# A change to a kernel

A Trainium2 kernel in raw Bass. Each change is traced through the code before it is run; then its result is given, and at the end why.

## The inputs

From the reference program:

~~~python
D_MODEL = 1024
BATCH = 1
SEQ = 256
DEPTH = 2
GRID_W = 64
CTX_LEN = 256
EPS = 1e-6
M_HEADS = 4
M_DH = D_MODEL // M_HEADS
M_WIDTH = M_HEADS * M_DH
M_CHUNK = 128
A_HEADS = 8
A_DH = D_MODEL // (2 * A_HEADS)
A_WIDTH = A_HEADS * 2 * A_DH
Q_BLOCK = 128
ROPE_BASE = 10000.0
H_WIDTH = D_MODEL
H_EMB = 33
H_FFN = 64
H_DECAY_MIN_PCT = 0.3
H_DECAY_MAX_PCT = 1.5
SHORT_CONV = 3
N_EXPERTS = 32
N_GROUPS = 4
TOPK_GROUPS = 1
TOP_K = 2
D_EXPERT = 512
MOE_BLOCK = 128
IN_SPLITS = (M_WIDTH, M_WIDTH, M_WIDTH, M_WIDTH, 4 * M_HEADS,
             A_WIDTH, A_WIDTH, A_WIDTH,
             H_WIDTH, H_WIDTH, H_WIDTH,
             3 * D_MODEL)
D_IN = sum(IN_SPLITS)
kernel_name = 'hybrid_mlstm_diffattn_hyena_moe_dit'
~~~

The reference program's inputs, by name, type and shape:

~~~text
x: float32 [1, 256, 1024]
c: float32 [1, 1024]
ctx: float32 [1, 256, 1024]
c_ctx: float32 [1024]
mod_w: float32 [2, 1024, 6144]
mod_b: float32 [2, 6144]
norm1_g: float32 [2, 1024]
norm2_g: float32 [2, 1024]
w_in: float32 [2, 1024, 13328]
merge_b: float32 [2, 3072]
m_conv_w: float32 [2, 3, 2048]
m_conv_b: float32 [2, 2048]
m_gate_b: float32 [2, 16]
m_norm_g: float32 [2, 256]
a_qnorm_g: float32 [2, 64]
a_knorm_g: float32 [2, 64]
a_lambda: float32 [2, 4, 64]
a_subln_g: float32 [2, 128]
h_conv_w: float32 [2, 3, 3072]
h_conv_b: float32 [2, 3072]
h_ffn_w1: float32 [2, 33, 64]
h_ffn_b1: float32 [2, 64]
h_ffn_w2: float32 [2, 64, 64]
h_ffn_b2: float32 [2, 64]
h_ffn_w3: float32 [2, 64, 2048]
h_freq: float32 [2, 64]
h_decay: float32 [2, 2048]
h_bias: float32 [2, 1024]
w_br_m: float32 [2, 1024, 1024]
w_br_a: float32 [2, 1024, 1024]
w_br_h: float32 [2, 1024, 1024]
w_out: float32 [2, 1024, 1024]
router_w: float32 [1024, 32]
router_b: float32 [32]
e_w1: float32 [2, 32, 1024, 512]
e_w3: float32 [2, 32, 1024, 512]
e_w2: float32 [2, 32, 512, 1024]
~~~

## The kernel

This version passes the check below. Parts that the changes do not touch are left out, as marked.

~~~python
import math
from contextlib import ExitStack, contextmanager
import numpy as np
import concourse.bass as bass
from concourse import mybir
P = 128
D = 1024
KC = D // P
SEQ = 256
NTOK = 2 * SEQ
DEPTH = 2
EPS = 1e-6
M_HEADS, M_DH = 4, 256
A_HEADS, A_DH = 8, 64
N_EXP, N_GRP, D_EXP, TOP_K = 32, 4, 512, 2
# ... lines 16 to 28 left out
AX = mybir.AxisListType
# ... lines 30 to 36 left out
SH1, SC1, G1, SH2, SC2, G2 = (8 * i for i in range(6))
# ... lines 38 to 62 left out
        self.rounded, self.split, self.done = (nc.alloc_semaphore(f"{name}_{what}") for what in ("rounded", "split", "done"))
# ... lines 64 to 73 left out
    def __init__(self, eng, sem, base=0):
        self.eng, self.sem, self.base, self.n = eng, sem, base, 0
# ... lines 76 to 82 left out
        self.A = A
LEFT, PARITY = [], [0]
@contextmanager
def stage(nc, *names):
    PARITY[0] = 1 - PARITY[0]
    sems = [nc.alloc_semaphore(f"{name}_{PARITY[0]}") for name in names]
    yield sems
    for s in LEFT:
        nc.release_semaphore(s)
    LEFT[:] = sems
def clear_left(sp):
    for s in LEFT:
        sp.sem_clear(s)
def keep_busy(pe, K, bank, n):
    for _ in range(n):
# ... lines 98 to 100 left out
        last = pe.matmul(out, lhs(k), rhs(k), start=(k == 0), stop=(k == n - 1))
    return last
def halves(K, hi_kib, lo_kib, n, chunks):
    shape = lambda a: a.rearrange("p (k t) -> p k t", k=chunks)
# ... lines 105 to 107 left out
def remainder(v, lo, raw, hi):
    return v.tensor_tensor(lo, raw, hi.bitcast(F32), ALU.subtract)
def split_accumulate(pe, out, lhs, rhs, n, before=None):
# ... lines 111 to 116 left out
        last = pe.matmul(out, l_hi, r_lo, start=False, stop=(k == n - 1))
# ... lines 118 to 144 left out
    t0, ns = spans(l)
# ... lines 146 to 148 left out
    w_hi, w_lo = gate_weights(K, branch, s)
# ... lines 150 to 152 left out
        last = pe.matmul(out, w_hi[:, k, :], K.Hlo[:, k, t0:], start=False, stop=(k == KC - 1))
# ... lines 154 to 181 left out
    for dst, src in filter_consts(K, 0)[2:4]:
        K.first.issue(act, 9, dst, src)
def load_first(sp, K):
    for dst, src in filter_consts(K, 0)[:2]:
        K.first.issue(sp, 12, dst, src)
    K.first.issue(sp, 5, K.X[:, :, :], K.A["xT"])
    for dst, src in filter_consts(K, 0)[4:6]:
# ... lines 189 to 191 left out
    for dst, src in ((K.modb, K.A["d_modb"]), (K.ident, K.A["d_ident"])):
# ... lines 193 to 199 left out
    for dst, src in constants:
        K.first.issue(sp, 6, dst, src)
def filter_consts(K, l):
    A = K.A
# ... lines 204 to 209 left out
    first = l == 0
# ... lines 211 to 217 left out
        zT, w1, w2, neg_t, _, delta, _ = (dst for dst, _ in filter_consts(K, l))
# ... lines 219 to 236 left out
        cT, th = (K.f(kib, KC * 2).rearrange("p (k s) -> p k s", s=2) for kib in (163, 163.25))
        sil = K.f(164, KC * 2 * COPIES).rearrange("p (k n) -> p k n", k=KC)
        rows = K.f(166, 512)
        two_pi_lo = 2 * math.pi - two_pi_hi
        K.mix_ahead = following = Ahead(nc, f"hyena{l}")
# ... lines 242 to 526 left out
    t0, ns = spans(l)
    nt = ns * SEQ
# ... lines 529 to 537 left out
        K.merge_ahead = ahead = Ahead(nc, f"merge{l}2")
# ... lines 539 to 602 left out
            def turn(u, s):
                pe.wait_ge(z_ready, u + 1)
                pe.wait_ge(z_copied, u)
                for q in range(2 * ns):
                    last = pe.transpose(turned[:, q * P:q * P + P], z[s][:, q * P:q * P + P], K.ident)
                last.then_inc(z_turned, 1)
# ... lines 609 to 801 left out
    t0, ns = spans(l)
    nt = ns * SEQ
# ... lines 804 to 811 left out
        K.mix_ahead = following = Ahead(nc, f"mix{l}{branch}")
# ... lines 813 to 820 left out
        y_hi, y_lo = halves(K, *{2: (164, 180), 1: (132, 148), 0: (128, 144)}[branch], KC * NTOK, KC)
        th = [K.f((104 if branch else 194) + 2 * s, nt) for s in range(2)]
        bank = lambda s, j: gate_bank(branch, s) + j
# ... lines 824 to 1025 left out
def stage_out(nc, K, l):
    t0, ns = spans(l)
    nt = ns * SEQ
    with stage(nc, "tile_in0", "tile_in1", "projected", "added", "squared", "summed", "w_rounded", "w_split", "y_rounded",
               "y_split") as (tile_in0, tile_in1, projected, added, squared, summed, w_rounded, w_split, y_rounded,
# ... lines 1031 to 1034 left out
        W = [halves(K, 168, 176, KC * 256, KC), halves(K, 88, 96, KC * 256, KC)]
        weights_of = lambda u: W[u % 2] if u else first_out(K)
        y_hi, y_lo = halves(K, 48, 152, KC * NTOK, KC)
        @block.sync
        def _(sp):
            def load(u, s):
                sp.dma_start(*out_tile(K, l, u, s)).then_inc(tile_in[s], 16)
            prefetch(sp, KC // 2, load, lambda u: sp.wait_ge(w_split, u + 1), K.early, tile_in)
            sp.wait_ge(projected, 2)
            sp.wait_ge(y_split, KC)
            for dst, src in moe_consts(K, l):
                K.early.issue(sp, 3, dst, src)
            for n, (dst, src) in enumerate(expert_tiles(K, l, 0, 0)):
                K.early.issue(sp, n // 2, dst, src)
            clear_left(sp)
# ... lines 1050 to 1116 left out
def stage_attention(nc, K, l):
    t0, ns = spans(l)
    nt = ns * SEQ
# ... lines 1120 to 1126 left out
    with stage(nc, *names) as (consts_in, tile_in0, tile_in1, lam_step, lam_sum, q_projected, k_projected, v_projected,
# ... lines 1128 to 1132 left out
        K.merge_ahead = ahead = Ahead(nc, f"merge{l}1")
        values_ahead = K.mix_ahead
        W = [halves(K, 160 + 8 * j, 164 + 8 * j, KC * P, KC) for j in range(3)]
# ... lines 1136 to 1156 left out
        def _(sp):
            sp.dma_start(rope, K.A["d_rope"]).then_inc(consts_in, 16)
            def load(u, s):
                sp.dma_start(*attention_tile(K, l, u, s)).then_inc(tile_in[s], 16)
            prefetch(sp, KC, load, lambda u: sp.wait_ge(w_split, u * 3 + 3), K.early, tile_in)
            for s in range(2):
                sp.wait_ge(w_split, (KC - 2 + s) * 3 + 3)
                K.early.issue(sp, s, *merge_tile(K, l, 1, s, s))
            sp.wait_ge(consts_in, 16)
            clear_left(sp)
# ... lines 1167 to 1216 left out
            def turn(u, n):
                pe.wait_ge(weighted, u * nq + n + 1)
                pe.wait_ge(copied, u * nq + n)
                for b in range(qtiles[n][1] // P):
                    last = pe.transpose(K.ps[:, 6, b * P:b * P + P], w[n % 2][:, b * P:b * P + P], K.ident)
                last.then_inc(turned, 1)
# ... lines 1223 to 1448 left out
def stage_mlstm(nc, K, l):
    t0, ns = spans(l)
    nt = ns * SEQ
# ... lines 1452 to 1457 left out
    with stage(nc, *names) as (raw_in0, raw_in1, w_rounded, w_split, qk_projected, centred, tapped, tanhed, qk_ready, v_projected,
# ... lines 1459 to 1469 left out
        first = [t0, t0, 0, 0]
        th = K.f(194, NTOK)
        V = K.f(127, 4 * 257).rearrange("p (t d) -> p t d", t=4)
        U = [K.f(105 + 2 * i, NTOK) for i in range(2)]
        W = [K.f(109 + 8 * i, 4 * NTOK).rearrange("p (b t) -> p b t", b=4) for i in range(2)]
        den = K.f(125, 16)
        K.merge_ahead = ahead = Ahead(nc, f"merge{l}0")
# ... lines 1477 to 1479 left out
        B, A, M, E, zero = (a[0:36, :] for a in (B_all, A_all, M_all, E_all, zero_all))
# ... lines 1481 to 1484 left out
        junk = K.f(126, 256)
# ... lines 1486 to 1488 left out
        parts = [(b, t0 if b < 2 else SEQ) for b in range(4)]
# ... lines 1490 to 1584 left out
            def turn(h):
                pe.wait_ge(scaled, h * NT + NT)
                pe.wait_ge(tapped, min(h + 2, LAST) * 4 + 2)
                pe.wait_ge(unit_out, 2 * h)
                for c in range(2):
                    for i, t in enumerate(tiles):
                        last = pe.transpose(K.ps[:, turn_bank(h) + c, i * P:i * P + P], K.hs[:, t, h, c * P:c * P + P], K.ident)
                    last.then_inc(turned, 1)
# ... lines 1593 to 1888 left out
def expert_tiles(K, l, e, s):
    up = lambda kib: K.f(kib, KC * D_EXP).rearrange("p (k f) -> p k f", k=KC)
    down = lambda kib: K.f(kib, 4 * D).rearrange("p (f d) -> p f d", f=4)
    places = (up(104 + 48 * s), up(120 + 48 * s), down(136 + 48 * s))
    return [(dst, K.A[w][l, bass.ds(e, 1)].rearrange("a p (k f) -> p (a k) f", k=k))
            for dst, w, k in zip(places, ("e_w1", "e_w3", "e_w2"), (KC, KC, 4))]
def stage_moe(nc, K, l):
    t0, ns = spans(l)
    nt = ns * SEQ
    T = nt // P
    A = TOP_K * nt
    SC = A // P
    S = SLOT // 2
    HF = D_EXP // 2
    OVER_STEP = 4
    over_steps = -(-((A - 1) // (S + 1)) // OVER_STEP)
    n_over = over_steps * OVER_STEP
    names = ("rooted", "scaled", "normed", "v_normed", "h_split", "slots_ready", "rows_made", "rows_copied", "diags", "w_ready", "pt_ready", "y_rounded", "y_split", "consts_in", "logits", "logits_copied", "logits_turned", "exped", "routed", "counted", "h_turned",
             "h_copied", "onehot", "gathered", "sorted_", "starts_turned", "starts_ready",
# ... lines 1908 to 1920 stand in the diff
        xg = [K.f(16 + 2 * s, KC * S).rearrange("p (k t) -> p k t", k=KC) for s in range(2)]
        th = [K.f(20 + s, HF) for s in range(2)]
        part, g = K.f(22, HF), K.f(23, HF)
        gT = [K.f(24 + s, HF).rearrange("p (j h t) -> p j h t", j=2, h=2) for s in range(2)]
        y = [K.f(26 + 2 * s, D // 2) for s in range(2)]
        xs = K.f(32 if l == 0 else 41, KC * (A + SLOT)).rearrange("p (k t) -> p k t", k=KC)
        ys = K.f(68, KC * (A + SLOT)).rearrange("p (k t) -> p k t", k=KC)
        dest = K.route[:, 0:2 * T].rearrange("p (t j) -> p t j", j=2)
        wsel = K.route[:, 8:8 + 2 * T].rearrange("p (t j) -> p t j", j=2)
        ints = K.ints
        START, EXPERT, OVER_E, OVER_S, OVER_N = 0, 40, 80, 96, 112
# ... lines 1932 to 1946 left out
        def load_up(sp, e, s, i):
            sp.dma_start(*expert_tiles(K, l, e, s)[i]).then_inc(up_in[s][i], 16)
        def load_down(sp, e, s):
            sp.dma_start(*expert_tiles(K, l, e, s)[2]).then_inc(w2_in[s], 16)
# ... lines 1951 to 1976 left out
        with nc.Block() as block:
# ... lines 1978 to 1988 left out
            place = lambda n: (n % T, slice(n // T * 512, n // T * 512 + 512))
# ... lines 1990 to 1993 left out
            cnt, cum, start, nb, cumb, ovr, le, zero32 = (K.f(late + 0.125 * i, 32) for i in range(8))
# ... lines 1995 to 2005 left out
            eb = tiny(9, 8)
            apart = lambda i, n: K.f((101 if l == 0 else 62) + 0.125 * i, n)
            movable, over, over_upto, chosen, at_block, step, twice = (apart(i, 32) for i in range(7))
# ... lines 2009 to 2014 stand in the diff
                K.early.hand_over(sp, 3, consts_in)
                K.early.hand_over(sp, 0, up_in[0][0])
                sp.sem_inc(up_in[0][1], 16)
                K.early.hand_over(sp, 1, w2_in0)
                for i in range(2):
                    load_up(sp, 1, 1, i)
                if ns == 1:
                    load_down(sp, 1, 1)
                clear_left(sp)
            @block.tensor
            def _(pe):
                keep_busy(pe, K, 3, 3 if ns == 2 else 2)
                pe.wait_ge(consts_in, 16)
                def turn(n):
                    i, hf = n % T, n // T
                    for c in range(4):
                        k = 4 * hf + c
                        last = pe.transpose(turn_bank(n)[:, c * P:c * P + P], K.H[:, k, t0 + i * P:t0 + i * P + P], K.ident)
                    last.then_inc(h_turned, 1)
# ... lines 2034 to 2078 left out
                    last.then_inc(sorted_, 1)
                n_first = KC * A // 512 * 3 // 4 if ns == 2 else KC
                for n in range(n_first):
                    gather(n)
# ... lines 2083 to 2088 stand in the diff
            @block.scalar
            def _(act):
                act.activation(rstd, total, ACT.Ln, scale=1.0 / D, bias=K.eps).then_inc(rooted, 1)
                act.wait_ge(rooted, 1)
                act.activation(rstd, rstd, ACT.Exp, scale=-0.5).then_inc(rooted, 1)
                for k in range(KC):
# ... lines 2095 to 2097 left out
                    for s in range(2 - ns, 2):
                        t = slice(s * SEQ, s * SEQ + SEQ)
                        act.activation(K.H[:, k, t], K.H[:, k, t], ACT.Identity, scale=K.gain[:, l, 1, k, s:s + 1],
                                       bias=K.mod[:, 48 * l + SH2 + k, s:s + 1]).then_inc(normed, 1)
                def rounded(ns_):
                    for m in ns_:
                        act.wait_ge(h_turned, m + 1)
                        i, d = place(turns[m])
                        act.activation(h_hi[:, i, d], turn_bank(turns[m]), ACT.Copy).then_inc(h_copied, 1)
                rounded(range(2))
                act.wait_ge(logits, 1)
                if ns == 2:
                    act.activation(logit_rows, K.ps[:, 3, 0:P], ACT.Copy).then_inc(logits_copied, 1)
                    act.wait_ge(logits_turned, 1)
                    act.activation(s_, K.ps[:, 3, P:2 * P].rearrange("p (t e) -> p t e", t=T), ACT.Exp, scale=-1.0).then_inc(exped, 1)
# ... lines 2113 to 2122 left out
            def _(v):
                ch = Chain(v, chain)
                def do(ins):
                    ch.then(ins)
                    ch.wait()
# ... lines 2128 to 2202 left out
                for c in range(A // 512):
                    at = slice(c * 512, c * 512 + 512)
                    for i in range(T):
                        do(v.tensor_scalar(oh[:, i, at], slot_iota[:, at], dest[:, i, 0:1], None, ALU.is_equal))
                        v.scalar_tensor_tensor(out=oh[:, i, at], in0=slot_iota[:, at], scalar=dest[:, i, 1:2], in1=oh[:, i, at].bitcast(F32),
                                               op0=ALU.is_equal, op1=ALU.add).then_inc(onehot, 1)
# ... lines 2209 to 2214 stand in the diff
                if EXTRAS:
                    do(v.tensor_tensor(cum, start, cnt, ALU.add))
                    do(v.tensor_copy(twice, chosen))
                    do(v.tensor_scalar(twice[:, 1:2], cnt[:, 1:2], float(S), None, ALU.is_gt))
# ... lines 2219 to 2222 left out
                if EXTRAS:
                    do(v.scalar_tensor_tensor(out=ovr, in0=twice, scalar=-float(S), in1=ovr, op0=ALU.mult, op1=ALU.add))
                do(v.tensor_scalar(le, cumb, K.pidx, None, ALU.is_le))
# ... lines 2226 to 2231 stand in the diff
                do(v.tensor_tensor(eb[:, 1:2], eb[:, 1:2], eb[:, 2:3], ALU.add))
                do(v.tensor_tensor(eb[:, 3:4], cumb[:, N_EXP - 1:N_EXP], K.pidx, ALU.is_gt))
                do(v.tensor_tensor(eb[:, 1:2], eb[:, 1:2], eb[:, 3:4], ALU.mult))
# ... lines 2235 to 2244 left out
                if EXTRAS:
# ... lines 2246 to 2262 left out
                    do(v.tensor_scalar(ovr, cum, -float(S + A), None, ALU.add))
                    sum_where(eb[:, 6:7], le, ovr)
                    do(v.tensor_tensor(eb[:, 5:6], eb[:, 5:6], eb[:, 6:7], ALU.add))
# ... lines 2266 to 2272 stand in the diff
                do(v.tensor_copy(ints[:, OVER_N:OVER_N + 1], eb[0:1, 7:8]))
                do(v.memset(xs[:, :, A:], 0.0))
                for j, o in enumerate((first, second)):
# ... lines 2276 to 2280 left out
                v.wait_ge(starts_turned, 1)
                do(v.tensor_copy(ints[:, OVER_E:OVER_E + 16], K.ps[0:1, 0, 0:16]))
                do(v.tensor_copy(ints[:, OVER_S:OVER_S + 16], K.ps[0:1, 0, P:P + 16]))
# ... lines 2284 to 2290 stand in the diff
        rows = K.f(48, 4 * nt).rearrange("p (r t) -> p r t", r=4)
        junk = [K.f(56 + 4 * n, 2 * nt) for n in range(2)]
        slot_of, w_slot = (K.f(64 + 0.25 * n, SC) for n in range(2))
        with nc.Block() as block:
            number = lambda eng: eng.value_load(ints[0:1, OVER_N:OVER_N + 1], min_val=0, max_val=n_over)
            @block.sync
            def _(sp):
                def refill(p, s, k, block, freed=None):
                    e = sp.value_load(ints[0:1, bass.ds(block + EXPERT, 1)], min_val=0, max_val=N_EXP - 1) if EXTRAS else p + 2
                    for i, sem in enumerate((half_up, up, down_done)):
                        sp.wait_ge(sem, k + 1)
                        if freed is not None:
                            sp.wait_ge((o_half, o_up, o_down)[i], freed)
                        if i < 2:
                            load_up(sp, e, s, i)
                        else:
                            load_down(sp, e, s)
# ... lines 2308 to 2339 left out
                def row(r):
                    parts = [(hi, None) for hi in (d_dest[r],)] if r < 2 else [(w_hi[r - 2], w_lo[r - 2])]
                    out = K.ps[:, (2, 6, 2, 6)[r], 0:nt]
                    pe.wait_ge(diags, (2, 2, 8, 8)[r])
                    if r >= 2:
                        pe.wait_ge(rows_copied, r - 1)
                    for hi, lo in parts:
                        last = pe.matmul(out, K.ones_r, hi.rearrange("p t n -> p (t n)"), start=True, stop=lo is None)
                        if lo is not None:
                            last = pe.matmul(out, K.ones_r, lo.rearrange("p t n -> p (t n)"), start=False, stop=True)
                    last.then_inc(rows_made, 1)
# ... lines 2351 to 2440 left out
                def take(e, s):
                    r = v.value_load(ints[0:1, bass.ds(e + START, 1)], min_val=0, max_val=A)
                    v.tensor_copy(xg[s], xs[:, :, bass.ds(r, S)]).then_inc(taken, 1)
# ... lines 2444 to 2462 left out
                def weigh(cs):
                    v.wait_ge(slots_ready, SC)
                    v.wait_ge(rows_copied, 4)
                    for c in cs:
                        if c >= 2:
                            v.wait_ge(w_ready, c - 1)
                        v.scalar_tensor_tensor(out=junk[c % 2], in0=rows[:, 0:2, :].rearrange("p r t -> p (r t)"), scalar=slot_of[:, c:c + 1],
                                               in1=rows[:, 2:4, :].rearrange("p r t -> p (r t)"), op0=ALU.is_equal, op1=ALU.mult,
                                               accum_out=w_slot[:, c:c + 1]).then_inc(w_ready, 1)
# ... lines 2472 to 2537 left out
        with nc.Block() as block:
# ... lines 2539 to 2542 left out
            def _(sp):
                if l + 1 < DEPTH:
                    for dst, src in filter_consts(K, l + 1):
                        K.early.issue(sp, 3, dst, src)
            @block.vector
            def _(v):
                def place(c):
                    v.tensor_scalar(pt[:, c, :], rows[:, 0, :], slot_of[:, c:c + 1], None, ALU.is_equal).then_inc(combine_step, 1)
                    v.wait_ge(combine_step, c + 1)
                    v.scalar_tensor_tensor(out=pt[:, c, :], in0=rows[:, 1, :], scalar=slot_of[:, c:c + 1], in1=pt[:, c, :].bitcast(F32),
                                           op0=ALU.is_equal, op1=ALU.add).then_inc(pt_ready, 1)
# ... lines 2554 to 2568 left out
            def _(pe):
                def turn(c):
                    for hf in range(2):
                        n = 2 * c + hf
                        if n >= 2:
                            pe.wait_ge(y_split, n - 1)
                        for k in range(4):
                            last = pe.transpose(K.ps[:, n % 2, k * P:k * P + P], ys[:, 4 * hf + k, c * P:c * P + P], K.ident)
                        last.then_inc(y_turned, 1)
                def products(c, d):
# ... lines 2579 to 2581 left out
                    if c == SC - 1:
                        last.then_inc(combined, 1)
                turn(0)
                for c in range(SC):
                    if c + 1 < SC:
                        turn(c + 1)
                    pe.wait_ge(pt_ready, c + 1)
                    pe.wait_ge(y_split, 2 * c + 2)
                    for d in range(banks):
                        products(c, d)
                for d in range(banks, KC):
                    pe.wait_ge(added, (d - banks + 1) * ns)
                    for c in range(SC):
                        products(c, d)
            @block.scalar
            def _(act):
                for n in range(2 * SC):
                    act.wait_ge(y_turned, n + 1)
# ... lines 2600 to 2612 stand in the diff
    with ExitStack() as ctx:
        sb = lambda n, s, d=F32: ctx.enter_context(nc.sbuf_tensor(n, s, d))
        arena_at = -(-nc.sbuf_base // 32) * 32
        low, high = sb("low_arena", [P, CUT * 256]), sb("high_arena", [P, (200 - CUT) * 256])
        rounded = {}
        def place(kib, n):
            at = int(kib * 256)
            assert at + n <= CUT * 256 or at >= CUT * 256, (kib, n)
            return low[:, at:at + n] if at < CUT * 256 else high[:, at - CUT * 256:at - CUT * 256 + n]
# ... lines 2622 to 2625 left out
        K.f, K.r = place, rounded_at
        K.i = lambda kib, n: place(kib, n).bitcast(I32)
        K.ring = lambda s, n=3072: place(64 + 12 * s, n)
        chunked = lambda kib: K.f(kib, KC * NTOK).rearrange("p (k t) -> p k t", k=KC)
        K.X, K.H, K.Y, K.YB = chunked(0), chunked(16), chunked(32), chunked(48)
        K.dft = K.f(172, 4 * 2 * SEQ).rearrange("p (c t n) -> p c t n", c=4, t=2)
        K.spec = K.f(180, 2 * 2 * D).rearrange("p (c f n) -> p c f n", c=2, f=2)
        K.neg_m = K.f(132, 8 * NTOK).rearrange("p (r t) -> p r t", r=8)
        K.gate_cols = K.f(148, 2 * 4 * 36).rearrange("p (j t r) -> p j t r", j=2, t=4)
        K.masks = K.f(150, 2 * 2 * SEQ).rearrange("p (d b t) -> p d b t", d=2, b=2)
        K.hs = K.f(154, 4 * D).rearrange("p (t h c) -> p t h c", t=4, h=M_HEADS)
        K.og = K.YB
        K.Hhi, K.Hlo = (K.r(kib, KC * NTOK).rearrange("p (k t) -> p k t", k=KC) for kib in (16, 88))
        ident = sb("ident", [P, P]); K.ident = ident[:, :]
        ones = sb("ones", [P, P]); K.ones = ones[:, :]
        ones_r = sb("ones_rounded", [P, P], F32R); K.ones_r = ones_r[:, :]
        group64 = sb("group64", [P, P]); K.group64 = group64[:, :]
        rot = sb("rot", [P, P]); K.rot = rot[:, :]
        before = sb("before", [P, P]); K.before = before[:, :]
        iota = sb("iota", [P, 32]); K.iota = iota[:, :]
        cols = sb("cols", [P, DEPTH * N_COLS]); K.cols = cols[:, :].rearrange("p (l n) -> p l n", l=DEPTH)
        mod = sb("mod", [P, DEPTH * 48 * 2]); K.mod = mod[:, :].rearrange("p (j s) -> p j s", s=2)
# ... lines 2648 to 2652 left out
        pidx = sb("pidx", [P, 1]); K.pidx = pidx[:, :]
        route = sb("route", [P, 16]); K.route = route[:, :]
        ints = sb("ints", [1, 128], I32); K.ints = ints[:, :]
        lam4 = sb("lam4", [A_DH, DEPTH * 4]); K.lam4 = lam4[:, :].rearrange("p (l n) -> p l n", l=DEPTH)
        ps = ctx.enter_context(nc.psum_tensor("ps", [P, 8, 512], F32))
        K.ps = ps[:, :, :]
        K.early = Early(nc, 4)
        K.first = Transfers(nc, "first_in", 13)
        for l in range(DEPTH):
            stage_norm_filter(nc, K, l)
            stage_hyena(nc, K, l)
            stage_merge(nc, K, l, 2, first=True)
            stage_attention(nc, K, l)
            stage_merge(nc, K, l, 1, first=False)
            stage_mlstm(nc, K, l)
# ... lines 2668 to 2674 stand in the diff
    t = np.arange(SEQ)
    ang = np.pi * np.outer(t, 2 * t + 1) / (2 * SEQ)
    tiles = lambda a: a.reshape(2, P, SEQ).transpose(1, 0, 2)
    dft = np.stack([tiles(np.cos(ang)), tiles(np.sin(ang)), tiles(np.cos(ang).T / SEQ), tiles(np.sin(ang).T / SEQ)], 1)
# ... lines 2679 to 2713 left out
    A = {"d_" + k: v for k, v in tables().items()}
# ... lines 2715 to 2722 left out
    cols = np.zeros((DEPTH, P, N_COLS), f)
# ... lines 2724 to 2740 left out
        for row, src in ((0, 0), (32, 8), (64, 4), (96, 12)):
# ... lines 2742 to 2769 left out
        A[name] = g[name].reshape(DEPTH, N_EXP, chunks, P, -1).transpose(0, 1, 3, 2, 4).reshape(DEPTH, N_EXP, P, -1)
# ... lines 2771 to 2773 left out
def kernel(**inputs):
# ... lines 2775 to 2778 left out
    args = {name: nc.dram_tensor("in_" + name, a.shape, F32, kind="ExternalInput").ap() for name, a in arrays.items()}
    args["outT"] = nc.dram_tensor("outT", (P, KC, SEQ), F32, kind="ExternalOutput").ap()
# ... lines 2781 to 2784 left out
~~~

## The check

Each version is built for the chip and then run in the instruction-level simulator with its race detector on. The run must end, and the outputs must be finite and agree with the reference within bounds. A version can fail by a data race, a semaphore race, a deadlock, NaN or inf, wrong values, a read of memory that it has not written, or a refusal by the build. The simulator fills memory that was never written with NaN and refuses most reads of bytes that still belong to an earlier tile.

## Change 1, to the kernel above

~~~diff
--- before.py
+++ after.py
@@ -1908,13 +1908,15 @@
              "o_in1", "o_in3", "o_in2", "o_taken", "o_half", "o_up", "o_tanh", "o_step", "o_gated", "o_turned", "o_copied", "o_down", "o_out", "o_back", "o_stored",
              "up_in0", "up_in1", "up_in2", "up_in3", "w2_in0", "w2_in1",
              "taken", "half_up", "up", "tanh_done", "gate_step", "gated", "g_turned", "g_copied", "down_done", "y_out", "y_back", "stored",
-             "y_turned", "combined", "added", "combine_step", "chain")
+             "y_turned", "combined", "added", "combine_step", "chain", "o_placed", "o_rounded", "o_split", "o_combined", "result_out")
     with stage(nc, *names) as (rooted, scaled, normed, v_normed, h_split, slots_ready, rows_made, rows_copied, diags, w_ready, pt_ready, y_rounded, y_split, consts_in, logits, logits_copied, logits_turned, exped, routed, counted, h_turned,
                                h_copied, onehot, gathered, sorted_, starts_turned, starts_ready,
                                o_in1, o_in3, o_in2, o_taken, o_half, o_up, o_tanh, o_step, o_gated, o_turned, o_copied, o_down, o_out, o_back, o_stored,
                                up_in0, up_in1, up_in2, up_in3, w2_in0, w2_in1,
                                taken, half_up, up, tanh_done, gate_step, gated, g_turned, g_copied, down_done, y_out, y_back, stored,
-                               y_turned, combined, added, combine_step, chain):
+                               y_turned, combined, added, combine_step, chain, o_placed, o_rounded, o_split, o_combined, result_out):
+        direct = ns == 1
+        slot_at, over_at, place_of = (K.f(88 + 0.25 * i, n) for i, n in enumerate((N_EXP, 16, 1)))
         up_in = [[up_in0, up_in1], [up_in2, up_in3]]
         w2_in = [w2_in0, w2_in1]
         w1, w3, w2 = ([expert_tiles(K, l, 0, s)[i][0] for s in range(2)] for i in range(3))
@@ -2009,6 +2011,7 @@
             in_order, upto, from_ = (apart(7 + 2 * i, 64) for i in range(3))
             behind = [apart(13 + 0.25 * i, EXTRAS + i) for i in range(2)]
             steps = apart(13.5, over_steps)
+            over_rows, over_limits = apart(20, 32), apart(21, 32)
             passed, zero64 = apart(14, 32 * (EXTRAS + 1)), apart(19, 64)
             @block.sync
             def _(sp):
@@ -2083,6 +2086,8 @@
                 pe.wait_ge(starts_ready, 1)
                 for m, j in enumerate((0, 1, 4, 5) if EXTRAS else (0, 1)):
                     last = pe.transpose(K.ps[0:1, 0, m * P:m * P + P], eb[:, j:j + 1], K.ident)
+                if direct:
+                    last = pe.matmul(K.ps[:, 1, 0:32], K.ones, over_rows, start=True, stop=True)
                 last.then_inc(starts_turned, 1)
                 for n in range(n_first, KC * A // 512):
                     gather(n)
@@ -2209,6 +2214,12 @@
                     if c == 0:
                         for n in range(T, 2 * T):
                             rest(n)
+                def own_slots(out, first_slot, end):
+                    do(v.tensor_scalar(out, first_slot, place_of, None, ALU.add))
+                    own = in_order[:, 0:out.shape[-1]]
+                    do(v.tensor_tensor(own, out, end, ALU.is_lt))
+                    do(v.scalar_tensor_tensor(out=out, in0=out, scalar=1.0, in1=own, op0=ALU.add, op1=ALU.mult))
+                    do(v.tensor_scalar(out, out, -1.0, None, ALU.add))
                 do(v.tensor_scalar(nb, cnt, float(S), None, ALU.is_gt))
                 for j in range(1, -(-(nt - S) // S)):
                     do(v.scalar_tensor_tensor(out=nb, in0=cnt, scalar=float(S + S * j), in1=nb, op0=ALU.is_gt, op1=ALU.add))
@@ -2226,6 +2237,9 @@
                 do(v.tensor_reduce(eb[:, 0:1], le, AX.X, ALU.add))
                 do(v.tensor_scalar(eb[:, 0:1], eb[:, 0:1], float(N_EXP - 1), None, ALU.min))
                 do(v.tensor_scalar(le, K.iota, eb[:, 0:1], None, ALU.is_equal))
+                if direct:
+                    do(v.tensor_tensor(step, le, cum, ALU.mult))
+                    do(v.tensor_reduce(eb[:, 4:5], step, AX.X, ALU.add))
                 do(v.tensor_tensor(le, le, ovr, ALU.mult))
                 do(v.tensor_reduce(eb[:, 1:2], le, AX.X, ALU.add))
                 do(v.tensor_scalar(eb[:, 2:3], K.pidx, -float(S), -float(S + A), ALU.mult, ALU.add))
@@ -2266,7 +2280,13 @@
                     do(v.tensor_scalar(eb[:, 5:6], eb[:, 5:6], float(A), None, ALU.add))
                 else:
                     do(v.tensor_copy(ints[:, START:START + 32], start[0:1, :]))
+                    for i, j in enumerate((1, 4)):
+                        do(v.tensor_scalar(over_rows[:, 16 * i:16 * i + 16], K.ident[:, 0:16], eb[:, j:j + 1], None, ALU.mult))
                 v.sem_inc(starts_ready, 1)
+                if direct:
+                    do(v.tensor_scalar(place_of, K.pidx, S - 0.5, -float(S), ALU.is_gt, ALU.mult))
+                    do(v.tensor_tensor(place_of, place_of, K.pidx, ALU.add))
+                    own_slots(slot_at, start, cum)
                 do(v.tensor_scalar(steps, K.iota[:, 0:over_steps], float(OVER_STEP), None, ALU.mult))
                 do(v.tensor_scalar(steps, steps, cumb[:, N_EXP - 1:N_EXP], float(OVER_STEP), ALU.is_lt, ALU.mult))
                 do(v.tensor_reduce(eb[:, 7:8], steps, AX.X, ALU.add))
@@ -2284,7 +2304,299 @@
                 if EXTRAS:
                     do(v.tensor_copy(ints[:, EXPERT:EXPERT + BLOCKS], K.ps[0:1, 0, 2 * P:2 * P + BLOCKS]))
                     do(v.tensor_copy(ints[:, START:START + BLOCKS], K.ps[0:1, 0, 3 * P:3 * P + BLOCKS]))
+                if direct:
+                    do(v.tensor_copy(over_limits, K.ps[:, 1, 0:32]))
+                    own_slots(over_at, over_limits[:, 0:16], over_limits[:, 16:32])
                 v.wait_ge(onehot, T * A // 512)
+        if direct:
+            xg = [K.f(16 + 2 * s, KC * S).rearrange("p (k t) -> p k t", k=KC) for s in range(2)]
+            y_hi, y_lo = ([K.r(kib + 2 * s, 512) for s in range(2)] for kib in (26, 62))
+            pt = [K.r(66 + s, nt) for s in range(2)]
+            rows = K.f(68, 4 * nt).rearrange("p (r t) -> p r t", r=4)
+            junk = K.f(72, 2 * nt)
+            w_slot = [K.f(74 + 0.25 * s, 1) for s in range(2)]
+            tiled = lambda a: a.rearrange("p (t n) -> p t n", t=T)
+            d_dest, w_hi, w_lo = ([tiled(K.r(kib + j, nt)) for j in range(2)] for kib in (76, 78, 80))
+            w_raw = [tiled(K.f(82 + j, nt)) for j in range(2)]
+            raised = lambda i: K.ps[:, i, 0:HF]
+            lowered = K.ps[:, 2, :]
+            total_of = lambda j: K.ps[:, 4 + j // 2, j % 2 * SEQ:j % 2 * SEQ + SEQ]
+            row_bank = lambda r: K.ps[:, 2 + r % 2, 0:nt]
+            FIRST, OPEN = N_EXP - 4, 2
+            with nc.Block() as block:
+                number = lambda eng: eng.value_load(ints[0:1, OVER_N:OVER_N + 1], min_val=0, max_val=n_over)
+                @block.sync
+                def _(sp):
+                    def refill(k, s, freed=None):
+                        for i, sem in enumerate((half_up, up, down_done)):
+                            sp.wait_ge(sem, k + 1)
+                            if freed is not None:
+                                sp.wait_ge((o_half, o_up, o_down)[i], freed)
+                            if i < 2:
+                                load_up(sp, k + 2, s, i)
+                            else:
+                                load_down(sp, k + 2, s)
+                    for k in range(OPEN):
+                        refill(k, k)
+                    with sp.Fori(0, (FIRST - 2 - OPEN) // 2) as i:
+                        for s in range(2):
+                            refill(i * 2 + (s + OPEN), s)
+                    n = number(sp)
+                    for sem in (half_up, up, down_done):
+                        sp.wait_ge(sem, FIRST - 1)
+                    for sem in (o_half, o_up, o_down):
+                        sp.sem_inc(sem, 1)
+                    with sp.Fori(0, over_steps) as i:
+                        with sp.If(n > i * OVER_STEP):
+                            for b in (i * OVER_STEP + j for j in range(OVER_STEP)):
+                                e = sp.value_load(ints[0:1, bass.ds(b + OVER_E, 1)], min_val=0, max_val=N_EXP - 1)
+                                for (dst, src), used, landed in zip(expert_tiles(K, l, e, 0), (o_half, o_up, o_down), (o_in1, o_in3, o_in2)):
+                                    sp.wait_ge(used, b + 1)
+                                    sp.dma_start(dst, src).then_inc(landed, 16)
+                    refill(FIRST - 2, 0, n + 1)
+                    refill(FIRST - 1, 1)
+                    for m in range(2):
+                        refill(FIRST + m, m)
+                    for j in range(KC // 2):
+                        sp.wait_ge(added, 2 * j + 2)
+                        sp.dma_start(K.A["outT"][:, 2 * j:2 * j + 2, :], K.X[:, 2 * j:2 * j + 2, SEQ:]).then_inc(result_out, 16)
+                    sp.wait_ge(result_out, KC // 2 * 16)
+                @block.tensor
+                def _(pe):
+                    def raise_one(s, i):
+                        w = (w1, w3)[i][s]
+                        for k in range(KC):
+                            for h in range(2):
+                                last = pe.matmul(raised(i)[h * S:h * S + S, :], xg[s][:, k, :], w[:, k, h * HF:h * HF + HF],
+                                                 start=(k == 0), stop=(k == KC - 1))
+                        return last
+                    def turn(s):
+                        for j in range(2):
+                            last = pe.transpose(raised(0)[:, j * P:j * P + P], g[:, j * P:j * P + P], K.ident)
+                        return last
+                    def lower_one(s):
+                        for f in range(4):
+                            for h in range(2):
+                                last = pe.matmul(lowered[h * S:h * S + S, :], gT[s][:, f % 2, f // 2, :], w2[s][:, f, h * 512:h * 512 + 512],
+                                                 start=(f == 0), stop=(f == 3))
+                        return last
+                    def combine(s, begin=False, end=False):
+                        for m in range(4):
+                            for n, y in enumerate((y_hi[s], y_lo[s])):
+                                for h in range(2):
+                                    half = slice(h * S, h * S + S)
+                                    last = pe.matmul(total_of(4 * h + m), y[half, m * P:m * P + P], pt[s][half, :],
+                                                     start=(begin and m % 2 == 0 and n == 0), stop=(end and m % 2 == 1 and n == 1))
+                        return last
+                    def row(r):
+                        pe.wait_ge(diags, 2 if r < 2 else 8)
+                        if r >= 2:
+                            pe.wait_ge(rows_copied, r - 1)
+                        parts = [d_dest[r]] if r < 2 else [w_hi[r - 2], w_lo[r - 2]]
+                        for n, part in enumerate(parts):
+                            last = pe.matmul(row_bank(r), K.ones_r, part.rearrange("p t n -> p (t n)"), start=(n == 0), stop=(n == len(parts) - 1))
+                        last.then_inc(rows_made, 1)
+                    def expert(k, s, first=False):
+                        pe.wait_ge(taken, k + 1)
+                        for i in range(2):
+                            pe.wait_ge(up_in[s][i], (k - s) * 8 + 16)
+                            raise_one(s, i).then_inc((half_up, up)[i], 1)
+                            if first:
+                                for r in (2 * i, 2 * i + 1):
+                                    row(r)
+                        if first:
+                            pe.wait_ge(rows_copied, 4)
+                        else:
+                            pe.wait_ge(y_split, k)
+                            combine(1 - s, begin=isinstance(k, int) and k == 1).then_inc(combined, 1)
+                        pe.wait_ge(gated, k + 1)
+                        turn(s).then_inc(g_turned, 1)
+                        pe.wait_ge(g_copied, k + 1)
+                        pe.wait_ge(w2_in[s], (k - s) * 8 + 16)
+                        lower_one(s).then_inc(down_done, 1)
+                    def finish(k, s, end=False):
+                        pe.wait_ge(y_split, k + 1)
+                        combine(s, end=end).then_inc(combined, 1)
+                    for k in range(OPEN):
+                        expert(k, k, first=k == 0)
+                    with pe.Fori(0, (FIRST - OPEN) // 2) as i:
+                        for s in range(2):
+                            expert(i * 2 + (s + OPEN), s)
+                    finish(FIRST - 1, 1)
+                    n = number(pe)
+                    with pe.Fori(0, over_steps) as i:
+                        with pe.If(n > i * OVER_STEP):
+                            for b in (i * OVER_STEP + j for j in range(OVER_STEP)):
+                                pe.wait_ge(o_in1, b * 16 + 16)
+                                pe.wait_ge(o_taken, b + 1)
+                                raise_one(0, 0).then_inc(o_half, 1)
+                                pe.wait_ge(o_in3, b * 16 + 16)
+                                raise_one(0, 1).then_inc(o_up, 1)
+                                pe.wait_ge(o_gated, b + 1)
+                                turn(0).then_inc(o_turned, 1)
+                                pe.wait_ge(o_copied, b + 1)
+                                pe.wait_ge(o_in2, b * 16 + 16)
+                                lower_one(0).then_inc(o_down, 1)
+                                pe.wait_ge(o_split, b + 1)
+                                combine(0).then_inc(o_combined, 1)
+                    for m in range(4):
+                        k, s = FIRST + m, m % 2
+                        pe.wait_ge(taken, k + 1)
+                        for i in range(2):
+                            pe.wait_ge(up_in[s][i], (k - s) * 8 + 16)
+                            raise_one(s, i).then_inc((half_up, up)[i], 1)
+                        if m:
+                            finish(k - 1, 1 - s)
+                        pe.wait_ge(gated, k + 1)
+                        turn(s).then_inc(g_turned, 1)
+                        pe.wait_ge(g_copied, k + 1)
+                        pe.wait_ge(w2_in[s], (k - s) * 8 + 16)
+                        lower_one(s).then_inc(down_done, 1)
+                    finish(N_EXP - 1, 1, end=True)
+                @block.scalar
+                def _(act):
+                    act.preload_act_table(ACT.Exp)
+                    def expert(k, s, first=False):
+                        act.wait_ge(half_up, k + 1)
+                        act.activation(th[s], raised(0), ACT.Tanh, scale=0.5).then_inc(tanh_done, 1)
+                        if first:
+                            for r in range(4):
+                                act.wait_ge(rows_made, r + 1)
+                                act.activation(rows[:, r, :], row_bank(r), ACT.Copy).then_inc(rows_copied, 1)
+                        act.wait_ge(g_turned, k + 1)
+                        act.activation(gT[s], raised(0).rearrange("p (j h t) -> p j h t", j=2, h=2), ACT.Copy).then_inc(g_copied, 1)
+                        act.wait_ge(down_done, k + 1)
+                        act.wait_ge(pt_ready, k + 1)
+                        if first or (isinstance(k, int) and k == 1):
+                            pass
+                        else:
+                            act.wait_ge(combined, k - 1)
+                        act.activation(y_hi[s], lowered, ACT.Copy, scale=w_slot[s]).then_inc(y_rounded, 1)
+                    for k in range(OPEN):
+                        expert(k, k, first=k == 0)
+                    with act.Fori(0, (FIRST - OPEN) // 2) as i:
+                        for s in range(2):
+                            expert(i * 2 + (s + OPEN), s)
+                    n = number(act)
+                    act.wait_ge(combined, FIRST)
+                    with act.Fori(0, over_steps) as i:
+                        with act.If(n > i * OVER_STEP):
+                            for b in (i * OVER_STEP + j for j in range(OVER_STEP)):
+                                act.wait_ge(o_half, b + 2)
+                                act.wait_ge(o_step, b + 1)
+                                act.activation(th[0], raised(0), ACT.Tanh, scale=0.5).then_inc(o_tanh, 1)
+                                act.wait_ge(o_turned, b + 1)
+                                act.activation(gT[0], raised(0).rearrange("p (j h t) -> p j h t", j=2, h=2), ACT.Copy).then_inc(o_copied, 1)
+                                act.wait_ge(o_down, b + 2)
+                                act.wait_ge(o_placed, b + 1)
+                                act.wait_ge(o_combined, b + 1)
+                                act.activation(y_hi[0], lowered, ACT.Copy, scale=w_slot[0]).then_inc(o_rounded, 1)
+                    act.wait_ge(o_combined, n + 1)
+                    for m in range(4):
+                        expert(FIRST + m, m % 2)
+                @block.vector
+                def _(v):
+                    def take(k, s):
+                        r = v.value_load(ints[0:1, bass.ds(k + START, 1)], min_val=0, max_val=A)
+                        v.tensor_copy(xg[s], xs[:, :, bass.ds(r, S)]).then_inc(taken, 1)
+                    def diagonals():
+                        spread = lambda out, cols: v.tensor_tensor(out, K.ident.rearrange("p (a n) -> p a n", a=1).to_broadcast([P, T, P]),
+                                                                   cols.to_broadcast([P, T, P]), ALU.mult)
+                        for j in range(2):
+                            spread(d_dest[j], dest[:, :, j:j + 1]).then_inc(diags, 1)
+                        for j in range(2):
+                            spread(w_raw[j], wsel[:, :, j:j + 1]).then_inc(diags, 1)
+                            spread(w_hi[j], wsel[:, :, j:j + 1]).then_inc(diags, 1)
+                        v.wait_ge(diags, 6)
+                        for j in range(2):
+                            remainder(v, w_lo[j], w_raw[j], w_hi[j]).then_inc(diags, 1)
+                    def weigh(s, slot):
+                        v.scalar_tensor_tensor(out=junk, in0=rows[:, 0:2, :].rearrange("p r t -> p (r t)"), scalar=slot,
+                                               in1=rows[:, 2:4, :].rearrange("p r t -> p (r t)"), op0=ALU.is_equal, op1=ALU.mult,
+                                               accum_out=w_slot[s])
+                        return v.tensor_scalar(pt[s], rows[:, 0, :], slot, None, ALU.is_equal)
+                    def mark(s, slot):
+                        return v.scalar_tensor_tensor(out=pt[s], in0=rows[:, 1, :], scalar=slot, in1=pt[s].bitcast(F32),
+                                                      op0=ALU.is_equal, op1=ALU.add)
+                    def place(k, s):
+                        slot = slot_at[:, bass.ds(k, 1)]
+                        if not (isinstance(k, int) and k < 2):
+                            v.wait_ge(combined, k - 1)
+                            v.wait_ge(y_split, k)
+                        else:
+                            v.wait_ge(rows_copied, 4)
+                        if not (isinstance(k, int) and k == 0):
+                            v.wait_ge(pt_ready, k)
+                        weigh(s, slot).then_inc(w_ready, 1)
+                        v.wait_ge(w_ready, k + 1)
+                        mark(s, slot).then_inc(pt_ready, 1)
+                    def split(k, s):
+                        v.wait_ge(y_rounded, k + 1)
+                        v.scalar_tensor_tensor(out=y_lo[s], in0=lowered, scalar=w_slot[s], in1=y_hi[s].bitcast(F32),
+                                               op0=ALU.mult, op1=ALU.subtract).then_inc(y_split, 1)
+                    def expert(k, s, then=True, alone=False):
+                        if not alone:
+                            split(k - 1, 1 - s)
+                        v.wait_ge(tanh_done, k + 1)
+                        v.scalar_tensor_tensor(out=part, in0=th[s], scalar=1.0, in1=raised(0), op0=ALU.add,
+                                               op1=ALU.mult).then_inc(gate_step, 1)
+                        place(k, s)
+                        v.wait_ge(up, k + 1)
+                        v.wait_ge(gate_step, k + 1)
+                        v.scalar_tensor_tensor(out=g, in0=part, scalar=0.5, in1=raised(1), op0=ALU.mult,
+                                               op1=ALU.mult).then_inc(gated, 1)
+                        if then:
+                            take(k + 2, s)
+                        v.wait_ge(g_turned, k + 1)
+                    for k in range(2):
+                        take(k, k)
+                    diagonals()
+                    for k in range(OPEN):
+                        expert(k, k, alone=k == 0)
+                    with v.Fori(0, (FIRST - 2 - OPEN) // 2) as i:
+                        for s in range(2):
+                            expert(i * 2 + (s + OPEN), s)
+                    for k in range(FIRST - 2, FIRST):
+                        expert(k, k % 2, then=False)
+                    split(FIRST - 1, 1)
+                    v.wait_ge(combined, FIRST)
+                    n = number(v)
+                    v.sem_inc(o_step, 1)
+                    v.sem_inc(o_combined, 1)
+                    with v.Fori(0, over_steps) as i:
+                        with v.If(n > i * OVER_STEP):
+                            for b in (i * OVER_STEP + j for j in range(OVER_STEP)):
+                                r = v.value_load(ints[0:1, bass.ds(b + OVER_S, 1)], min_val=0, max_val=A)
+                                slot = over_at[:, bass.ds(b, 1)]
+                                v.wait_ge(o_up, b + 1)
+                                v.tensor_copy(xg[0], xs[:, :, bass.ds(r, S)]).then_inc(o_taken, 1)
+                                v.wait_ge(o_combined, b + 1)
+                                weigh(0, slot).then_inc(o_placed, 1)
+                                v.wait_ge(o_tanh, b + 1)
+                                v.scalar_tensor_tensor(out=part, in0=th[0], scalar=1.0, in1=raised(0), op0=ALU.add,
+                                                       op1=ALU.mult).then_inc(o_step, 1)
+                                v.wait_ge(o_step, b + 2)
+                                v.wait_ge(o_up, b + 2)
+                                v.scalar_tensor_tensor(out=g, in0=part, scalar=0.5, in1=raised(1), op0=ALU.mult,
+                                                       op1=ALU.mult).then_inc(o_gated, 1)
+                                v.wait_ge(o_placed, b + 1)
+                                v.wait_ge(o_rounded, b + 1)
+                                mark(0, slot).then_inc(o_stored, 1)
+                                v.wait_ge(o_stored, b + 1)
+                                v.scalar_tensor_tensor(out=y_lo[0], in0=lowered, scalar=w_slot[0], in1=y_hi[0].bitcast(F32),
+                                                       op0=ALU.mult, op1=ALU.subtract).then_inc(o_split, 1)
+                    for m in range(2):
+                        take(FIRST + m, m)
+                    v.wait_ge(o_combined, n + 1)
+                    for m in range(4):
+                        expert(FIRST + m, m % 2, then=m < 2, alone=m == 0)
+                    split(N_EXP - 1, 1)
+                    v.wait_ge(combined, N_EXP)
+                    for d in range(KC):
+                        v.scalar_tensor_tensor(out=K.X[:, d, SEQ:], in0=total_of(d), scalar=K.mod[:, 48 * l + G2 + d, 1:2],
+                                               in1=K.X[:, d, SEQ:], op0=ALU.mult, op1=ALU.add).then_inc(added, 1)
+                    v.wait_ge(added, KC)
+            return
         tiled = lambda a: a.rearrange("p (t n) -> p t n", t=T)
         d_dest, w_hi, w_lo = ([tiled(K.r(kib + 2 * j, nt)) for j in range(2)] for kib in (32, 36, 40))
         w_raw = [tiled(K.f(44 + 2 * j, nt)) for j in range(2)]
@@ -2600,13 +2912,6 @@
                     act.wait_ge(w_ready, SC)
                     act.activation(y_hi[:, n // 2, n % 2 * 512:n % 2 * 512 + 512], K.ps[:, n % 2, :], ACT.Copy,
                                    scale=w_slot[:, n // 2:n // 2 + 1]).then_inc(y_rounded, 1)
-def stage_result(nc, K):
-    with stage(nc, "result_out") as (result_out,), nc.Block() as block:
-        @block.sync
-        def _(sp):
-            sp.dma_start(K.A["outT"], K.X[:, :, SEQ:]).then_inc(result_out, 16)
-            sp.wait_ge(result_out, 16)
-            clear_left(sp)
 def build(nc, A):
     K = Core(A)
     LEFT.clear()
@@ -2668,7 +2973,6 @@
             stage_merge(nc, K, l, 0, first=False)
             stage_out(nc, K, l)
             stage_moe(nc, K, l)
-        stage_result(nc, K)
     return K
 def tables():
     f = np.float32
~~~

### Trace

1. Diff hunks.
- Names: five new semaphores; `direct = ns == 1`; `slot_at`, `over_at`, `place_of` at 88, 88.25 and 88.5 KiB.
- `over_rows`, `over_limits` at `apart(20)`, `apart(21)`.
- PE: a matmul into bank 1, columns 0:32, before `starts_turned`.
- Vector: helper `own_slots`, using `in_order` as scratch; `eb[:, 4:5]`; `over_rows`; `place_of`; `slot_at`; `over_at`.
- New block for `direct`: experts streamed with banks 0, 1 (raised), 2 (lowered), 2/3 (rows), 4 to 7 (totals); output DMA on `result_out`; `return`.
- `stage_result` and its call are removed.

2. Do the small buffers collide? `apart` steps 0.125 KiB, base 62 at l=1. `zero64 = apart(19, 64)` covers units 19 and 20, so `over_rows` (unit 20) overlays its second half. Who uses `zero64`? The using lines are left out. The 64-wide arrays sit with `behind` and `passed`, sized by EXTRAS, and the direct path indexes START by expert, filling `over_rows` only in the branch without EXTRAS. No printed use of `zero64` meets `over_rows`. `in_order` has 64 columns and is used for 32 or 16. `xs` occupies 41 to 61 (8*640 floats = 20 KiB), below 62. Old `ys` ends at 88, so `slot_at` begins above it; other users of 88 in the first block are not printed.

3. Are the slot values right? `place_of` is p for p<64 and p-64 otherwise. `own_slots` gives `start+place` where it is below `cum`, else (0)-1 = -1. Overflow: `over_rows` is a diagonal of `eb1` (start) and `eb4` (end), and `ones` times it spreads block b's value to column b. over_steps = ceil((511//65)/4) = 2, so at most 8 blocks fit 16 columns. An unused block has start A=512, not below any end, giving -1. `le` is still one-hot when `eb4` is formed, before `le*ovr`. Closed.

4. Is bank 1 free for the new matmul? With ns=1, `n_first` is KC=8 and 8*512//512=8, so no gather follows it. `over_rows` is complete by `do` before `starts_ready`, and `starts_turned` rides the later matmul. The earlier gathers' banks and their copies are in left-out lines, so this place stays unproved.

5. Layout of the new block, in KiB: xg 16-20, th 20-22, part/g 22-24, gT 24-26, y_hi 26-30, xs 41-61, y_lo 62-66, pt 66-68, rows 68-72, junk 72-74, w_slot 74 and 74.25, d_dest 76-78, w_hi 78-80, w_lo 80-82, w_raw 82-84, slot_at 88. No overlaps, and `apart` data is dead by then (`ints`, `slot_at`, `over_at` carry the results).

6. Accumulation flags. Does the second start in `combine` wipe the first? `total_of(4*h+m)`: h=0 goes to banks 4, 5; h=1 to 6, 7. Start occurs at m=0 and m=2, n=0, once per bank. m=1 and m=3 then find clear bits in columns 256:512 and overwrite, as the Trainium skill's PSUM page describes for a bank shared by groups in disjoint columns. Later combines add. The two row tiles (partitions 0:64, 64:128) use different banks, so row tiles do not collide. Begin holds only for k==1, which combines expert 0. The final stop comes at m odd, n=1, each bank's last matmul.

7. Rows. diags: d_dest gives 2, w_raw/w_hi gives 6, w_lo gives 8. Row 2 rewrites bank 2 after `rows_copied` 1, row 3 rewrites bank 3 after 2. `lower_one` in bank 2 waits `rows_copied` 4. Closed.

8. Steady trip, k=2, s=0. PE: taken 3, up_in[0] 32, raises; y_split 2, combine(1) makes combined 2; gated 3; turn into bank 0, after Vector's part read (it waits `gate_step`); g_copied 3; lower into bank 2, whose readers for k=1 finished by y_split 2. Scalar: y_hi[0] needs combined 1, expert 0's combine: right. Vector: split(1), part, place(2) with combined 1 before pt[0], g, take(4) after `up` 3. No circular wait: y_rounded 2 for split(1) needs down_done 2 and pt_ready 2, both from trip 1.

9. `w_ready` is attached to the pt instruction, not to the accumulating one before it. Is `w_slot` complete for Scalar? Scalar waits `pt_ready`, from `mark`, a third Vector instruction behind a wait on `w_ready`; the Vector queue is strict FIFO by the skill, and the accumulator write has a later completed instruction behind it plus a wait. The same holds for `o_placed`, which follows one later instruction. No printed line breaks it there.

10. Weights. refill(0), refill(1), then 12 trips of two cover k=2..25 and load 4..27. For 28, up_in[0] must reach 28*8+16=240 = 15 loads (0,2,..,28). For 29 also 240. Each refill waits half_up/up/down_done k+1, so only one load per semaphore is pending.

11. Overflow, b=0. sp raises o_half, o_up, o_down to 1 after expert 26 is done. o_in1 16; Vector copies xg[0] on o_up 1; PE raises make o_half and o_up 2. Scalar waits o_half 2 and o_step 1. Can another increment meet these early? PE's o_half needs o_in1, which needs sp's; PE's o_combined needs o_split, which needs o_rounded, itself after o_combined 1. Unique. pt[0] and y_hi[0] wait o_combined b+1. mark finishes (o_stored) before split, so PE's combine after o_split sees pt whole. b=7 waits 8 or 9 of the same counters. n is a multiple of 4, so the taken trips match, and refill(26) waits n+1. With n=0 it needs only sp's own 1.

12. take(28), take(29) make taken 30; after an overflow block xg[0] is free because Vector waited o_up b+2. m=0: no finish, combined 28, y_split 28. m=1: finish(28) waits y_split 29. Scalar needs combined 27..30 for k=28..31, met at least one trip earlier each time. The end gives combined 32, and Vector waits N_EXP before reading banks 4 to 7.

13. Output: added 2, 4, 6, 8 release four DMAs on disjoint chunks; only the full 64 is waited for. Was the removed `clear_left` needed? No later stage reuses those semaphores, and the old version also left its own last one set. `return` inside `with stage` still runs the release.

14. Operands: gT index (f%2, f//2) matches f = 2h+j; each Vector instruction has at most one PSUM tensor. `slot_at[:, bass.ds(k, 1)]` is a per-partition scalar at a register offset; the Trainium skill does not say it is refused.

15. Weighing: no fault follows from the printed lines. The riskiest new access is the bank 1 matmul with its unseen earlier gathers, next the 88 KiB placement. Among visible ones the riskiest is pt/y reuse, closed by `v.wait_ge(combined, k - 1)` and `act.wait_ge(combined, k - 1)`. The forecast is a pass.

Verdict before the run: it passes the check (chance of passing: 71 in 100).

### Result

The version passed the check.

## Why change 1 passed

A near version failed with a data race:

~~~text
PsumBankConflict: PSUM bank conflict (core 0): Activation READ(ps) and the earlier PE WRITE(ps) both use PSUM bank 0, partitions 0-31, and nothing orders them: the earlier instruction is PE instruction #10434 and engine Activation is only synchronized with PE instructions through #10425.
Prior Instruction I-19878 :  PE Matmult out=[dt.float32@ps_set+256:[[4096, 64], [1, 256]]] in=[dt.float32@high_arena_set+5632:[[24576, 128], [1, 256]], dt.float32@low_arena_set+4288:[[26624, 128], [1, 64]]] start_tensor_calc=False stop_tensor_calc=False tile_size=(128, 64) tile_position=(0, 0) 
[cut]
~~~

From that version to this one (the hunks that bear on the fault; 7 others are left out):

~~~diff
--- before.py
+++ after.py
@@ -2319,8 +2319,8 @@
             d_dest, w_hi, w_lo = ([tiled(K.r(kib + j, nt)) for j in range(2)] for kib in (76, 78, 80))
             w_raw = [tiled(K.f(82 + j, nt)) for j in range(2)]
-            raised = lambda s, i: K.ps[:, s, i * HF:i * HF + HF]
-            lowered = lambda s: K.ps[:, 2 + s, :]
+            raised = lambda i: K.ps[:, i, 0:HF]
+            lowered = K.ps[:, 2, :]
             total_of = lambda j: K.ps[:, 4 + j // 2, j % 2 * SEQ:j % 2 * SEQ + SEQ]
-            row_bank = lambda r: K.ps[:, 2 + r % 2, r // 2 * nt:r // 2 * nt + nt]
+            row_bank = lambda r: K.ps[:, 2 + r % 2, 0:nt]
             FIRST, OPEN = N_EXP - 4, 2
             with nc.Block() as block:
@@ -2368,15 +2368,15 @@
                         for k in range(KC):
                             for h in range(2):
-                                last = pe.matmul(raised(s, i)[h * S:h * S + S, :], xg[s][:, k, :], w[:, k, h * HF:h * HF + HF],
+                                last = pe.matmul(raised(i)[h * S:h * S + S, :], xg[s][:, k, :], w[:, k, h * HF:h * HF + HF],
                                                  start=(k == 0), stop=(k == KC - 1))
                         return last
                     def turn(s):
                         for j in range(2):
-                            last = pe.transpose(raised(s, 0)[:, j * P:j * P + P], g[:, j * P:j * P + P], K.ident)
+                            last = pe.transpose(raised(0)[:, j * P:j * P + P], g[:, j * P:j * P + P], K.ident)
                         return last
                     def lower_one(s):
                         for f in range(4):
                             for h in range(2):
-                                last = pe.matmul(lowered(s)[h * S:h * S + S, :], gT[s][:, f % 2, f // 2, :], w2[s][:, f, h * 512:h * 512 + 512],
+                                last = pe.matmul(lowered[h * S:h * S + S, :], gT[s][:, f % 2, f // 2, :], w2[s][:, f, h * 512:h * 512 + 512],
                                                  start=(f == 0), stop=(f == 3))
                         return last
@@ -2391,4 +2391,6 @@
                     def row(r):
                         pe.wait_ge(diags, 2 if r < 2 else 8)
+                        if r >= 2:
+                            pe.wait_ge(rows_copied, r - 1)
                         parts = [d_dest[r]] if r < 2 else [w_hi[r - 2], w_lo[r - 2]]
                         for n, part in enumerate(parts):
@@ -2457,5 +2459,5 @@
                     def expert(k, s, first=False):
                         act.wait_ge(half_up, k + 1)
-                        act.activation(th[s], raised(s, 0), ACT.Tanh, scale=0.5).then_inc(tanh_done, 1)
+                        act.activation(th[s], raised(0), ACT.Tanh, scale=0.5).then_inc(tanh_done, 1)
                         if first:
                             for r in range(4):
~~~

The passing version most easily breaks where PE starts the w3 product while Activation takes `th[s]` from the w1 product. `half_up` orders that read only after the w1 matmuls; nothing orders it against `raise_one(s, 1)`, which follows. In the near version, `raised = lambda s, i: K.ps[:, s, i * HF:i * HF + HF]` put both products in bank `s`.

The message fits this. The PE write is at ps+256 with 256 columns, so it is `raised(0, 1)`. Its operands are `xg[0]` at k=3 (4288 = 4096 + 3*64) and the tile at 104 + 22 = 126 KiB, which is `w3[0]` at 120 plus 6 KiB. The message does not name the columns of the Activation read, but Activation reads bank 0 only in the Tanh and in the `gT` copy, and the copy waits for the `turn` that follows the w3 product, so the read is the Tanh.

The rule is in the message and in the Trainium skill's PSUM page: two engines must not touch one bank and quadrant unordered, even at disjoint columns.

Now `raised = lambda i: K.ps[:, i, 0:HF]` puts w1 in bank 0 and w3 in bank 1. Bank 0 is rewritten by `turn` only after `gated`, and by the next raise only after `g_copied`. Bank 1's reader ends before `gated`. Bank 2 is guarded by `pe.wait_ge(y_split, k)` ahead of the next `lower_one`. For the rows, `pe.wait_ge(rows_copied, r - 1)` guards reuse of banks 2 and 3; a run without it alone was not run.

The trace in hindsight. The forecast was right. Step 8 rightly traced the later reuse: `turn` rewrites bank 0 after the gated wait, and bank 2 is rewritten after y_split 2. Step 7 rightly closed the row banks. The gap is that no step asks whether the w3 matmuls may run beside the Tanh read. Step 1 lists "banks 0, 1 (raised)", but step 8 never uses that separation, and step 15 names pt/y reuse as the visible risk instead. Steps 2 and 4 rested on left-out lines (users of 88 KiB, of `zero64`, and of bank 1). The pass settles these for the simulator, as it does step 14's register-offset scalar; on a chip they were not run.

To carry over. When a change signals one product's completion and lets TensorE go on to a second product while another engine reads the first, check that the two products lie in different PSUM banks, since disjoint columns of one bank do not separate them.
